# A change to a kernel

A Trainium2 kernel in Tile. Each change is traced through the code before it is run; then its result is given, and at the end why.

## The inputs

From the reference program:

~~~python
D_MODEL = 1024
BATCH = 1
SEQ = 2048
DEPTH = 1
HEAD_DIM = 64
FOX_HEADS = 8
SB_HEADS = 4
POOL_GROUPS = 4
POOL_WINDOWS = (2, 4, 8, 16)
POOL_GROUP_DIM = 64
FOX_W = FOX_HEADS * HEAD_DIM
SB_W = SB_HEADS * HEAD_DIM
POOL_W = POOL_GROUPS * POOL_GROUP_DIM
D_MIX = FOX_W + POOL_W + SB_W
Q_BLOCK = 128
EPS = 1e-6
NEG = -1e30
IN_SPLITS = (
    FOX_W, FOX_W, FOX_W, FOX_W,
    FOX_HEADS,
    POOL_W, POOL_W,
    SB_W, SB_W, SB_W, SB_W,
)
D_IN = sum(IN_SPLITS)
kernel_name = "hybrid_fox_pool_stickbreak_parallel_heads"
_drawn_inputs = setup_inputs
def setup_inputs(seed: int = 0) -> dict:
    key = jax.random.key(seed)
    ks = jax.random.split(key, 10)
    x = jax.random.normal(ks[0], (BATCH, SEQ, D_MODEL), jnp.float32)
    norm_g = 1.0 + 0.02 * jax.random.normal(ks[1], (DEPTH, D_MODEL), jnp.float32)
    w_in = jax.random.normal(ks[2], (DEPTH, D_MODEL, D_IN), jnp.float32) * D_MODEL ** -0.5
    b_f = jax.random.uniform(ks[3], (DEPTH, FOX_HEADS), jnp.float32, 1.0, 4.0)
    q_norm_g = 1.0 + 0.02 * jax.random.normal(ks[4], (DEPTH, HEAD_DIM), jnp.float32)
    k_norm_g = 1.0 + 0.02 * jax.random.normal(ks[5], (DEPTH, HEAD_DIM), jnp.float32)
    w_pool = jax.random.normal(ks[6], (DEPTH, POOL_GROUPS, POOL_GROUP_DIM, POOL_GROUP_DIM), jnp.float32) * POOL_GROUP_DIM ** -0.5
    pool_scale = 1.0 + 0.02 * jax.random.normal(ks[7], (DEPTH, POOL_W), jnp.float32)
    w_out = jax.random.normal(ks[8], (DEPTH, D_MIX, D_MODEL), jnp.float32) * D_MIX ** -0.5
    return {"x": x, "norm_g": norm_g, "w_in": w_in, "b_f": b_f, "q_norm_g": q_norm_g,
            "k_norm_g": k_norm_g, "w_pool": w_pool, "pool_scale": pool_scale, "w_out": w_out}
def setup_inputs(seed=0):
    import zlib
    import numpy as np
    out = dict(_drawn_inputs(seed))
    spreads = {}
    factors = {'norm_g': 5.034, 'q_norm_g': 8.0, 'k_norm_g': 8.0, 'pool_scale': 8.0}
    for name, (base, spread) in spreads.items():
        noise = np.random.default_rng([zlib.crc32(name.encode()), seed]).standard_normal(out[name].shape)
        drawn = base * np.exp(spread * noise) if base else spread * noise
        out[name] = __import__('jax').numpy.asarray(drawn.astype(out[name].dtype))
    for name, factor in factors.items():
        out[name] = (out[name] * factor).astype(out[name].dtype)
    return out
~~~

## The kernel

This version passes the check below.

~~~python
import math
from contextlib import ExitStack
import concourse.bass as bass
import concourse.tile as tile
from concourse import mybir
from concourse._compat import with_exitstack
from concourse.masks import make_identity
F32 = mybir.dt.float32
F16 = mybir.dt.float16
BF16 = mybir.dt.bfloat16
AF = mybir.ActivationFunctionType
ALU = mybir.AluOpType
AX = mybir.AxisListType
PSUM = bass.MemoryType.PSUM
DRAM = bass.MemoryType.DRAM
P = 128
KT = 8
D = 1024
HD = 64
NH = 4
EPS = 1e-6
HS = 1024.0
WS = 32768.0
QS = 4096.0
PS = 16384.0
BS = 1024.0
NEG = -2.0 ** 120
LB = 5
LEAD = 10
DEPTH = 3
TB = 5
PB = 5
FHIA = "sv"
FHIB = "v"
FLO = "gg"
SHI = "sv"
SLO = "gg"
SA = "v"
LX = 3
PAT = [9, 9, 10, 10, 11, 11, 12, 12, 13, 13, 14, 14, 15, 15, 15, 15]
XTRA = 32
LEAD0 = 8
LEADS = {}
VB = 5
GB = 1
XD = 8
HQ = "yyyyyyyy"
HF = 3
LAH = (1, 1, 1, 1, 1)
XB = 2
HPX = (0, 0, 0, 0, 0)
QB4 = "y"
QW = "y"
QPARK = "s"
QLX = "s"
QGAT = "s"
QCD = "g"
QSPR = "s"
QMIX = "y"
QOL = "s"
QOR = "s"
QOUT = "y"
PN = 4
MN = 2
ML = 1
OA = 1
IA = (1,)
IB = (0, 15)
IS = (0, 15)
IO = (0,)
M1 = 2
M2 = 1
M3 = 3
M4 = 1
HOOK = 3
X1 = 1
X0 = 2
PBK = 5
CU0 = 3
RO0 = 6
LTA = (16, 16, 20)
LTB = (16, 16, 20)
LTS = (10, 10, 10)
KB = 5
QB = 1
QNB = 1
QTB = 3
WINDOWS = (2, 4, 8, 16)
@with_exitstack
def hybrid(ctx: ExitStack, tc, xN, w_in, w_out, ng, b_f, qg, kg, w_pool, p_scale, bands, out):
    nc = tc.nc
    v, s, g, t, sy = nc.vector, nc.scalar, nc.gpsimd, nc.tensor, nc.sync
    S = xN.shape[0]
    NT = S // P
    CH = min(1024, S)
    const = ctx.enter_context(tc.tile_pool(name="const", bufs=1))
    wpl = ctx.enter_context(tc.tile_pool(name="wpl", bufs=KT))
    big = ctx.enter_context(tc.tile_pool(name="big", bufs=1))
    xp = ctx.enter_context(tc.tile_pool(name="xp", bufs=2))
    at = ctx.enter_context(tc.tile_pool(name="at", bufs=2))
    sm = ctx.enter_context(tc.tile_pool(name="sm", bufs=3))
    pj = ctx.enter_context(tc.tile_pool(name="pj", bufs=3, space=PSUM))
    ps = ctx.enter_context(tc.tile_pool(name="ps", bufs=2, space=PSUM))
    po = ctx.enter_context(tc.tile_pool(name="po", bufs=1, space=PSUM))
    def pick(pattern, k):
        return {"v": v, "g": g, "s": s}[pattern[k % len(pattern)]]
    def dq(k):
        return {"y": sy, "s": s, "g": g}[k]
    dr = ctx.enter_context(tc.tile_pool(name="dr", bufs=1, space=DRAM))
    mix = [dr.tile([P, D], F32, name=f"mix{j}", tag=f"mix{j}") for j in range(NT)]
    gat = [dr.tile([P, D], F32, name=f"gat{j}", tag=f"gat{j}") for j in range(NT)]
    xTd = [dr.tile([P, 2, KT, P], F16, name=f"xTd{j}", tag=f"xTd{j}") for j in range(NT)]
    cd = [dr.tile([8, P], F32, name=f"cd{j}", tag=f"cd{j}") for j in range(NT)]
    s.preload_act_table_set("natural_log_exp_and_others")
    ident = const.tile([P, P], F32, name="ident")
    make_identity(nc, ident)
    ones = const.tile([P, P], F32, name="ones")
    g.memset(ones, 1.0)
    tri = const.tile([P, P], F32, name="tri")
    g.affine_select(tri, ones, [[-1, P]], ALU.is_ge, 0.0, base=0, channel_multiplier=1)
    id16 = const.tile([P, P], BF16, name="id16")
    g.tensor_copy(id16, ident)
    zero = at.tile([P, P], BF16, name="zero", tag="oa")
    g.memset(zero, 0.0)
    cmask = const.tile([P, P], BF16, name="cmask")
    g.affine_select(cmask, zero, [[1, P]], ALU.is_ge, NEG, base=0, channel_multiplier=-1)
    ngt = const.tile([P, KT], F32, name="ngt")
    bft = const.tile([P, 8], F32, name="bft")
    qgt = const.tile([P, HD], F32, name="qgt")
    kgt = const.tile([P, HD], F32, name="kgt")
    gain = const.tile([P, HD], F32, name="gain")
    gmax = const.tile([P, 1], F32, name="gmax")
    ginv = const.tile([P, 1], F32, name="ginv")
    c1 = const.tile([P, 1], F32, name="c1")
    c1i = const.tile([P, 1], F32, name="c1i")
    def gains():
        v.tensor_tensor(gain, qgt, kgt, ALU.mult)
        v.tensor_reduce(gmax, gain, AX.X, ALU.max, apply_absolute_value=True)
        v.tensor_scalar(gmax, gmax, 1e-20, None, ALU.max, ALU.bypass)
        v.reciprocal(ginv, gmax)
        v.tensor_scalar(gain, gain, ginv[:, 0:1], None, ALU.mult, ALU.bypass)
        v.tensor_scalar(c1, gmax, 1.0 / (8.0 * QS * QS), None, ALU.mult, ALU.bypass)
        v.reciprocal(c1i, c1)
    tiny = const.tile([P, 1], F32, name="tiny")
    g.memset(tiny, 1e-30)
    nsum = const.tile([P, 8], F32, name="nsum")
    g.memset(nsum, 0.0)
    def rsqrt(y, a, n, tag):
        l_ = sm.tile([P, n], F32, name=f"l_{tag}", tag=f"rs{n}")
        s.activation(l_, a, AF.Ln)
        s.activation(y, l_, AF.Exp, scale=-0.5)
        q_ = sm.tile([P, n], F32, name=f"q_{tag}", tag=f"rs{n}")
        v.tensor_tensor(q_, y, y, ALU.mult)
        v.tensor_tensor(q_, q_, a, ALU.mult)
        v.tensor_scalar(q_, q_, -0.5, 1.5, ALU.mult, ALU.add)
        v.tensor_tensor(y, y, q_, ALU.mult)
    class Weights:
        def __init__(self, name, src, c0, widths, gains):
            self.name, self.src, self.c0, self.widths, self.gains = name, src, c0, widths, gains
            self.n = sum(widths)
            self.fa = const.tile([P, KT * len(widths)], F32, name=f"fa{name}")
            self.nf = KT * len(widths)
        def raw(self, kt, a, what):
            c = self.c0 + sum(self.widths[:a])
            wr = xp.tile([P, self.widths[a]], F32, name=f"{what}{self.name}_{kt}_{a}", tag="raw", bufs=LX)
            dq(QW).dma_start(wr, self.src[kt * P:(kt + 1) * P, c:c + self.widths[a]])
            return wr
        def measure(self, kt):
            for a, n in enumerate(self.widths):
                wr = self.raw(kt, a, "wm")
                junk = at.tile([P, n], BF16, name=f"jk{self.name}_{kt}_{a}", tag="pp", bufs=PB)
                acc = self.fa[:, a * KT + kt:a * KT + kt + 1]
                s.activation(junk, wr, AF.Square, scale=ngt[:, kt:kt + 1] if self.gains else 1.0, accum_out=acc)
        def scale(self):
            nm = self.name
            fs = sm.tile([P, 2], F32, name=f"fs{nm}", tag="fs", bufs=1)
            g.memset(fs, 0.0)
            v.tensor_reduce(fs[:, 0:1], self.fa[:, 0:self.nf], AX.X, ALU.add)
            pb = ps.tile([P, 1024], F32, name=f"pb{nm}", tag="sp")
            t.matmul(pb[:, 0:2], ones, fs, start=True, stop=True)
            sw = const.tile([P, 1], F32, name=f"sw{nm}")
            s.activation(sw, pb[:, 0:1], AF.Ln, bias=tiny[:, 0:1])
            s.activation(sw, sw, AF.Exp, scale=-0.5)
            v.tensor_scalar(sw, sw, WS, None, ALU.mult, ALU.bypass)
            iw = const.tile([P, 1], F32, name=f"iw{nm}")
            v.reciprocal(iw, sw)
            ks = const.tile([P, KT], F32, name=f"ks{nm}")
            if self.gains:
                v.tensor_scalar(iw, iw, 1.0 / HS, None, ALU.mult, ALU.bypass)
                v.tensor_scalar(ks, ngt, sw[:, 0:1], None, ALU.mult, ALU.bypass)
            else:
                v.tensor_copy(ks, sw.broadcast_to([P, KT]))
            self.ks, self.iw, self.sw = ks, iw, sw
        def load(self, into):
            self.w = []
            for kt in range(KT):
                row = []
                for a, n in enumerate(self.widths):
                    wr = self.raw(kt, a, "wr")
                    wt = into(kt, a)
                    sc = self.ks[:, kt:kt + 1]
                    s.activation(wt[:, 0, :], wr, AF.Copy, scale=sc)
                    v.scalar_tensor_tensor(wt[:, 1, :], wr, sc, wt[:, 0, :], ALU.mult, ALU.subtract)
                    row.append(wt)
                self.w.append(row)
                yield kt
        def slots(self, kt, a):
            if a:
                return const.tile([P, 2, self.widths[a]], F16, name=f"w{self.name}_{kt}_{a}")
            return wpl.tile([P, 2, self.widths[a]], F16, name=f"w{self.name}_{kt}", tag="w")
        def fetch(self, kt):
            n = self.widths[0]
            if kt == 0:
                self.held = big.tile([P, KT, n], F32, name="held", tag="aux")
                self.heldf = at.tile([P, KT, self.widths[1]], F32, name="heldf", tag="qn", bufs=QNB)
                s.dma_start(self.heldf, self.src[:, self.c0 + n:self.c0 + self.n].rearrange("(k p) c -> p k c", p=P))
                self.raw = lambda kt, a, what: self.heldf[:, kt] if a else self.held[:, kt]
            sy.dma_start(self.held[:, kt], self.src[kt * P:(kt + 1) * P, self.c0:self.c0 + n])
        def weigh(self, kt, eng):
            held = self.held[:, kt]
            junk = at.tile([P, self.widths[0]], BF16, name=f"jh_{kt}", tag="pp", bufs=PB)
            acc = self.fa[:, kt:kt + 1]
            if eng is s:
                s.activation(junk, held, AF.Square, scale=ngt[:, kt:kt + 1], accum_out=acc)
            else:
                v.tensor_tensor_reduce(junk, held, held, self.g2[:, kt:kt + 1], 0.0, ALU.mult, ALU.add, acc)
        def weigh_few(self):
            self.g2 = sm.tile([P, KT], F32, name="g2", tag="g2", bufs=1)
            v.tensor_tensor(self.g2, ngt, ngt, ALU.mult)
            jf = sm.tile([P, KT, 8], F32, name="jf", tag="jf", bufs=1)
            v.tensor_tensor(jf, self.heldf, ngt.unsqueeze(2).broadcast_to([P, KT, 8]), ALU.mult)
            v.tensor_tensor(jf, jf, jf, ALU.mult)
            v.tensor_reduce(self.fa[:, KT:KT + 1], jf, AX.XY, ALU.add)
    def project(psum, x, w, a, c0, n):
        for kt in range(KT):
            wt = w.w[kt][a]
            for i, (xa, wa) in enumerate(((0, 0), (0, 1), (1, 0))):
                t.matmul(psum, x[:, xa, kt, :], wt[:, wa, c0:c0 + n], start=(kt == 0 and i == 0), stop=(kt == KT - 1 and i == 2))
            yield
    def together(gens, extra=None):
        for kt in range(KT):
            if extra:
                next(extra)
            for gen in gens:
                next(gen)
                yield
    def pairs16(hi, lo, src, scale):
        s.activation(hi, src, AF.Copy, scale=scale)
        v.scalar_tensor_tensor(lo, src, scale, hi, ALU.mult, ALU.subtract)
    def rows_of(j):
        xn = xp.tile([P, D], F32, name=f"xn{j}", tag="raw", bufs=LX)
        sy.dma_start(xn, xN[j * P:(j + 1) * P, :])
        return xn
    def squares(j, xn):
        junk = at.tile([P, D], BF16, name=f"xj{j}", tag="pp", bufs=PB)
        ssq = sm.tile([P, 1], F32, name=f"ssq{j}", tag="ssq")
        s.activation(junk, xn, AF.Square, accum_out=ssq)
        return ssq
    def unit_of(j, ssq):
        v.tensor_scalar(ssq, ssq, 1.0 / D, EPS, ALU.mult, ALU.add)
        r = sm.tile([P, 1], F32, name=f"r{j}", tag="r")
        rsqrt(r, ssq, 1, f"x{j}")
        v.tensor_scalar(r, r, HS, None, ALU.mult, ALU.bypass)
        return r
    def make_x(j, rows=None):
        if rows is None:
            xn = rows_of(j)
            rows = xn, unit_of(j, squares(j, xn))
        xn, r = rows
        return transpose_rows(xn, r, f"x{j}", j)
    def transpose_rows(src, scale, tag, park=None):
        pp = at.tile([P, 2 * D], F16, name=f"pp{tag}", tag="pp", bufs=PB)
        pairs16(pp[:, 0:D], pp[:, D:2 * D], src, scale[:, 0:1])
        x = xp.tile([P, 2, KT, P], F16, name=f"xT{tag}", tag="xT", bufs=XB)
        sy.dma_start_transpose(x.rearrange("p a k t -> p (a k) t"), pp)
        if park is not None:
            keep_x(park, x)
        return x
    def keep_x(j, x):
        dq(QPARK).dma_start(xTd[j], x)
    def load_x(j, ph):
        x = xp.tile([P, 2, KT, P], F16, name=f"xT{ph}{j}", tag="xT", bufs=XB)
        dq(QLX).dma_start(x, xTd[j])
        return x
    def chunks(base):
        c0 = base
        while c0 < S:
            e = min(S, (c0 // CH + 1) * CH)
            yield c0, e
            c0 = e
    def scores(h, qT, Kc, c0, c1_, tag, mask):
        sp = ps.tile([P, 1024], F32, name=f"sp{tag}", tag="sp")
        off = c0 % CH
        b = c0
        while b < c1_:
            e = min(c1_, (b // 512 + 1) * 512)
            m_ = mask and b == c0
            for a in range(2):
                t.matmul(sp[:, b - c0 + off:e - c0 + off], qT[:, a * NH + h, :], Kc[b // 512][:, h, b % 512:b % 512 + e - b], start=(a == 0), stop=(a == 1 and not m_))
            if m_:
                t.matmul(sp[:, off:off + P], id16, cmask, start=False, stop=True)
            b = e
        return sp[:, off:off + c1_ - c0]
    def split_t(p32, n, tag, hi_eng, lo_eng):
        pp = at.tile([P, 2 * CH], F16, name=f"pp{tag}", tag="pp", bufs=PB)
        hi, lo = pp[:, 0:n], pp[:, n:2 * n]
        if hi_eng is s:
            s.copy(hi, p32)
        else:
            hi_eng.tensor_copy(hi, p32)
        lo_eng.tensor_tensor(lo, p32, hi, ALU.subtract)
        tt = at.tile([P, 2 * CH // P, P], F16, name=f"tt{tag}", tag="tt", bufs=TB)
        sy.dma_start_transpose(tt[:, :2 * n // P, :], pp[:, :2 * n])
        return tt
    def pv(o, h, parts, Vc):
        first = True
        for n_, (c0, c1_, tt) in enumerate(parts):
            nb = (c1_ - c0) // P
            for b in range(nb):
                jj = c0 // P + b
                vt = Vc[jj // 4][:, jj % 4, h, :]
                last = n_ == len(parts) - 1 and b == nb - 1
                t.matmul(o[:, 0:P], tt[:, b, :], vt, start=first, stop=False)
                t.matmul(o[:, 0:HD], tt[:, nb + b, :], vt[:, 0:HD], start=False, stop=last)
                first = False
    def heads(ap):
        return ap.rearrange("p (h d) -> p h d", h=NH)
    def stacks(tag, j, qsrc, ksrc, sc, Kc):
        qs = at.tile([P, 2, NH, P], F16, name=f"qs{tag}", tag="qs", bufs=QB)
        ks = at.tile([P, NH, P], F16, name=f"ks{tag}", tag="ks")
        qh, ql = qs[:, 0, :, 0:HD], qs[:, 0, :, HD:P]
        pairs16(ks[:, :, 0:HD], ks[:, :, HD:P], heads(ksrc), sc)
        pairs16(qh, ql, heads(qsrc), sc)
        v.tensor_copy(qs[:, 1, :, HD:P], qh)
        v.tensor_copy(qs[:, 1, :, 0:HD], ql)
        qT = at.tile([P, 2 * NH, P], F16, name=f"qT{tag}", tag="qT", bufs=QTB)
        if j % 4 == 3:
            Kc[j // 4] = big.tile([P, NH, 512], F16, name=f"K{tag}", tag="K", bufs=KB)
        o_ = (j % 4) * P
        sy.dma_start_transpose(Kc[j // 4][:, :, o_:o_ + P], ks.rearrange("p h d -> p (h d)"))
        sy.dma_start_transpose(qT, qs.rearrange("p a h d -> p (a h d)"))
        return qT
    def values(ph, i, j, Vc, src):
        if i % 4 == 0:
            Vc[j // 4] = big.tile([P, 4, NH, P], F16, name=f"V{ph}_{i}", tag="V", bufs=VB)
        vt = Vc[j // 4][:, j % 4, :, :]
        pairs16(vt[:, :, 0:HD], vt[:, :, HD:P], heads(src), 1.0 / WS)
    ring = [0]
    def keep_gate(ph, i, j, src, iw, c):
        if ph == "p" or ph == "s" and i > 2:
            gt = phases[3].spare(2 + ring[0] % 5)
            ring[0] += 1
        else:
            gt = at.tile([P, 256], F32, name=f"gt{ph}_{i}", tag="gt", bufs=GB)
        s.activation(gt, src, AF.Copy, scale=iw[:, 0:1])
        dq(QGAT).dma_start(gat[j][:, c:c + 256], gt)
    class Fox:
        def __init__(self, ph, w, cols):
            self.ph, self.w, self.cols = ph, w, cols
            self.first = ph == "a"
            self.col = 0 if self.first else 256
            self.Vc = {}
            self.ctx = {}
            self.late = None
        def start(self):
            ph = self.ph
            self.Kc = {}
            self.negc = big.tile([P, NH, S], F32, name=f"negc{ph}", tag="aux")
            iw = self.w.iw
            self.i2 = const.tile([P, 1], F32, name=f"i2{ph}")
            v.tensor_scalar(self.i2, iw, iw[:, 0:1], 1.0 / HD, ALU.mult, ALU.mult)
            self.iq = const.tile([P, 1], F32, name=f"iq{ph}")
            v.tensor_scalar(self.iq, iw, QS, None, ALU.mult, ALU.bypass)
            self.iv = const.tile([P, 1], F32, name=f"iv{ph}")
            v.tensor_scalar(self.iv, iw, WS, None, ALU.mult, ALU.bypass)
        def x(self, i):
            j = NT - 1 - i
            return make_x(j) if self.first else load_x(j, self.ph)
        def forget(self, i, j, x, cff):
            pf = pj.tile([P, 512], F32, name=f"pf{i}", tag="pj")
            for _ in project(pf[:, 0:8], x, self.w, 1, cff, 8):
                pass
            return pf, self.logs(i, pf)
        def logs(self, i, pf, scale=None):
            u = sm.tile([P, 8], F32, name=f"u{i}", tag="u")
            v.scalar_tensor_tensor(u, pf[:, 0:8], (self.w.iw if scale is None else scale)[:, 0:1], bft, ALU.mult, ALU.add)
            e = sm.tile([P, 8], F32, name=f"e{i}", tag="e")
            s.activation(e, u, AF.Abs)
            s.activation(e, e, AF.Exp, scale=-1.0)
            w1 = sm.tile([P, 8], F32, name=f"w1{i}", tag="w1")
            v.tensor_scalar(w1, e, 1.0, None, ALU.add, ALU.bypass)
            lw = sm.tile([P, 8], F32, name=f"lw{i}", tag="lw")
            s.activation(lw, w1, AF.Ln)
            v.scalar_tensor_tensor(w1, w1, 1.0, e, ALU.subtract, ALU.subtract)
            v.tensor_tensor(lw, lw, w1, ALU.subtract)
            v.tensor_scalar(u, u, -1.0, 0.0, ALU.mult, ALU.max)
            nl = sm.tile([P, 8], F32, name=f"nl{i}", tag="nl")
            v.tensor_tensor(nl, lw, u, ALU.add)
            v.tensor_scalar(nl, nl, c1i[:, 0:1], None, ALU.mult, ALU.bypass)
            return nl
        def cumulate(self, i, j, pf, nl):
            t.matmul(pf[:, 64:72], tri, nl, start=True, stop=False)
            t.matmul(pf[:, 64:72], ones, nsum, start=False, stop=True)
            v.tensor_tensor(nsum, nsum, nl, ALU.add)
            cn = sm.tile([P, 8], F32, name=f"cn{i}", tag="cn")
            v.tensor_copy(cn, pf[:, 64:72])
            return pf, cn
        def rows(self, i, j, pf, cn):
            t.transpose(pf[0:8, 128:256], cn, ident)
            cr = sm.tile([8, P], F32, name=f"cr{i}", tag="cr")
            v.tensor_copy(cr, pf[0:8, 128:256])
            dq(QCD).dma_start(cd[j], cr)
        def begin(self, xn):
            self.pf0 = po.tile([P, 512], F32, name="pf0", tag="o")
            self.both = ps.tile([P, 1024], F32, name="pqkv0", tag="sp")
            xt = ps.tile([P, 1024], F32, name="xt0", tag="sp")
            for kt in range(KT):
                t.transpose(xt[:, kt * P:(kt + 1) * P], xn[:, kt * P:(kt + 1) * P], ident)
            self.xg = at.tile([P, KT, P], F32, name="xg0", tag="tt", bufs=TB)
            v.tensor_tensor(self.xg, xt.rearrange("p (k b) -> p k b", k=KT), ngt.unsqueeze(2).broadcast_to([P, KT, P]), ALU.mult)
        def direct(self, kt):
            w = self.w
            edge = dict(start=kt == 0, stop=kt == KT - 1)
            t.matmul(self.pf0[:, 0:8], self.xg[:, kt], w.heldf[:, kt], **edge)
            for c in (0, 512):
                t.matmul(self.both[:, c:c + 512], self.xg[:, kt], w.held[:, kt, c:c + 512], **edge)
        def rescale(self, r):
            rr = sm.tile([P, 1], F32, name="r0", tag="r0", bufs=1)
            v.tensor_scalar(rr, r, 1.0 / HS, None, ALU.mult, ALU.bypass)
            f0 = sm.tile([P, 1], F32, name="f0", tag="f0", bufs=1)
            v.tensor_scalar(f0, r, self.w.sw[:, 0:1], None, ALU.mult, ALU.bypass)
            self.qkv0 = at.tile([P, 1024], F32, name="qkv0", tag="L", bufs=LB)
            s.activation(self.qkv0[:, 0:512], self.both[:, 0:512], AF.Copy, scale=f0[:, 0:1])
            s.activation(self.qkv0[:, 512:1024], self.both[:, 512:1024], AF.Copy, scale=f0[:, 0:1])
            self.late = (self.pf0, self.logs(0, self.pf0, rr), 0)
        def opened(self):
            j = NT - 1
            pqk, pvg = self.qkv0[:, 0:512], self.qkv0[:, 512:1024]
            self.ctx[0] = self.normed(0, j, pqk)
            values(self.ph, 0, j, self.Vc, pvg[:, 0:256])
            keep_gate(self.ph, 0, j, pvg[:, 256:512], self.w.iw, 0)
        def belated(self, n):
            if self.late and n == CU0:
                pf, nl, i = self.late
                self.pfc = self.cumulate(i, NT - 1 - i, pf, nl)
            elif self.late and n == RO0:
                i = self.late[2]
                self.rows(i, NT - 1 - i, *self.pfc)
                self.spread(NT - 1 - i)
                self.late = None
        def spread(self, j):
            h0 = 0 if self.first else NH
            blk = slice(j * P, (j + 1) * P)
            dq(QSPR).dma_start(self.negc[:, :, blk], cd[j][h0:h0 + NH, :].partition_broadcast(P))
        def proj(self, i, x):
            ph, w = self.ph, self.w
            j = NT - 1 - i
            cq, cv, cff = self.cols
            h0 = 0 if self.first else NH
            if self.first and i == 0:
                for _ in range(16):
                    yield
                return
            pqk = pj.tile([P, 512], F32, name=f"pqk{ph}_{i}", tag="pj")
            if i in (IA if self.first else IB):
                pvg = pj.tile([P, 512], F32, name=f"pvg{ph}_{i}", tag="pj")
                extra = None
                if cff is not None:
                    pf = pj.tile([P, 512], F32, name=f"pf{i}", tag="pj")
                    extra = project(pf[:, 0:8], x, w, 1, cff, 8)
                n = 0
                for _ in together([project(pqk, x, w, 0, cq, 512), project(pvg, x, w, 0, cv, 512)], extra):
                    n += 1
                    self.belated(n)
                    yield
                if cff is not None:
                    nl = self.logs(i, pf)
                    self.late = (pf, nl, i)
                self.ctx[i] = self.normed(i, j, pqk)
                if cff is None:
                    self.spread(j)
                values(ph, i, j, self.Vc, pvg[:, 0:256])
                keep_gate(ph, i, j, pvg[:, 256:512], w.iw, h0 * HD)
                return
            if cff is not None:
                pf, nl = self.forget(i, j, x, cff)
            n = 0
            for _ in project(pqk, x, w, 0, cq, 512):
                n += 1
                self.belated(n)
                yield
            if cff is not None:
                pf, cn = self.cumulate(i, j, pf, nl)
            qT = self.normed(i, j, pqk)
            pvg = pj.tile([P, 512], F32, name=f"pvg{ph}_{i}", tag="pj")
            n = 0
            for _ in project(pvg, x, w, 0, cv, 512):
                n += 1
                if n == 3 and cff is not None:
                    self.rows(i, j, pf, cn)
                yield
            self.spread(j)
            values(ph, i, j, self.Vc, pvg[:, 0:256])
            keep_gate(ph, i, j, pvg[:, 256:512], w.iw, h0 * HD)
            self.ctx[i] = qT
        def normed(self, i, j, pqk):
            ph = self.ph
            qn = at.tile([P, 512], F32, name=f"qn{ph}_{i}", tag="qn", bufs=QNB)
            s.activation(qn, pqk, AF.Square)
            ss = sm.tile([P, 8], F32, name=f"ss{ph}_{i}", tag="ss")
            v.tensor_reduce(ss, qn.rearrange("p (h d) -> p h d", d=HD), AX.X, ALU.add)
            v.tensor_scalar(ss, ss, self.i2[:, 0:1], EPS, ALU.mult, ALU.add)
            f = sm.tile([P, 8], F32, name=f"f{ph}_{i}", tag="f")
            rsqrt(f, ss, 8, f"qk{ph}_{i}")
            v.tensor_scalar(f, f, self.iq[:, 0:1], None, ALU.mult, ALU.bypass)
            v.tensor_tensor(qn.rearrange("p (h d) -> p h d", d=HD), pqk.rearrange("p (h d) -> p h d", d=HD),
                            f.unsqueeze(2).broadcast_to([P, 2 * NH, HD]), ALU.mult)
            g.tensor_tensor(heads(qn[:, 256:512]), heads(qn[:, 256:512]), gain.unsqueeze(1).broadcast_to([P, NH, HD]), ALU.mult)
            return stacks(f"{ph}_{i}", j, qn[:, 0:256], qn[:, 256:512], 1.0, self.Kc)
        def qk(self, i, h):
            ph, negc = self.ph, self.negc
            j = NT - 1 - i
            qT = self.ctx[i]
            cs = list(chunks(j * P))
            n_ = len(cs)
            mm = sm.tile([P, 2], F32, name=f"mm{ph}_{i}_{h}", tag="mm")
            ls = []
            for a, (c0, c1_) in enumerate(cs):
                tag = f"{ph}_{i}_{h}_{a}"
                sp = scores(h, qT, self.Kc, c0, c1_, tag, a == 0)
                lt = at.tile([P, CH], F32, name=f"L{tag}", tag="L", bufs=LB)
                lt = lt[:, :c1_ - c0]
                v.tensor_tensor_reduce(lt, sp, negc[:, h, c0:c1_], c1[:, 0:1], 4 * NEG if a == 0 else mm[:, a - 1:a],
                                       ALU.add, ALU.max, mm[:, a:a + 1])
                ls.append(lt)
            nm = sm.tile([P, 1], F32, name=f"nm{ph}_{i}_{h}", tag="nm")
            v.tensor_scalar(nm, mm[:, n_ - 1:n_], -1.0, math.log(PS), ALU.mult, ALU.add)
            la = sm.tile([P, 2], F32, name=f"la{ph}_{i}_{h}", tag="la")
            parts = []
            for a, (c0, c1_) in enumerate(cs):
                s.activation(ls[a], ls[a], AF.Exp, bias=nm[:, 0:1], accum_out=la[:, a:a + 1])
                tt = split_t(ls[a], c1_ - c0, f"{ph}_{i}_{h}_{a}", pick(FHIA if ph == "a" else FHIB, h + a), pick(FLO, h + a))
                parts.append((c0, c1_, tt))
            if n_ == 2:
                v.tensor_tensor(la[:, 0:1], la[:, 0:1], la[:, 1:2], ALU.add)
            rl = sm.tile([P, 1], F32, name=f"rl{ph}_{i}_{h}", tag="rl", bufs=6)
            v.reciprocal(rl, la[:, 0:1])
            v.tensor_tensor(rl, rl, self.iv, ALU.mult)
            return parts, rl
        def pv(self, i, h, parts, rl):
            j = NT - 1 - i
            if h == 0:
                self.om = at.tile([P, 256], F32, name=f"om{self.ph}_{i}", tag="om")
            self.finish(self.om, h, parts, rl, f"{self.ph}_{i}_{h}")
            if h == NH - 1:
                c = self.col
                dq(QMIX).dma_start(mix[j][:, c:c + 256], self.om)
        def finish(self, om, h, parts, scale, tag):
            o = po.tile([P, 512], F32, name=f"o{tag}", tag="o")
            pv(o, h, parts, self.Vc)
            oa = at.tile([P, HD], F32, name=f"oa{tag}", tag="oa")
            s.activation(oa, o[:, 0:HD], AF.Copy, scale=scale[:, 0:1])
            v.scalar_tensor_tensor(om[:, h * HD:(h + 1) * HD], o[:, HD:P], scale[:, 0:1], oa, ALU.mult, ALU.add)
    class Stick(Fox):
        def __init__(self, w):
            self.ph, self.w = "s", w
            self.Vc, self.ctx, self.late = {}, {}, None
            self.first = False
            self.col = 768
        def start(self):
            iw = self.w.iw
            self.Kc = {}
            self.c2 = const.tile([P, 1], F32, name="c2")
            v.tensor_scalar(self.c2, iw, iw[:, 0:1], WS * WS / 8.0, ALU.mult, ALU.mult)
            self.nc2 = const.tile([P, 1], F32, name="nc2")
            v.tensor_scalar(self.nc2, self.c2, -1.0, None, ALU.mult, ALU.bypass)
            self.io = const.tile([P, 1], F32, name="io")
            v.tensor_scalar(self.io, iw, WS / PS, None, ALU.mult, ALU.bypass)
        def proj(self, i, x):
            w = self.w
            j = NT - 1 - i
            pqk = pj.tile([P, 512], F32, name=f"pqks_{i}", tag="pj")
            if i in IS:
                pvg = pj.tile([P, 512], F32, name=f"pvgs_{i}", tag="pj")
                yield from together([project(pqk, x, w, 0, 0, 512), project(pvg, x, w, 0, 512, 512)])
            else:
                yield from project(pqk, x, w, 0, 0, 512)
            qT = stacks(f"s_{i}", j, pqk[:, 0:256], pqk[:, 256:512], 1.0 / WS, self.Kc)
            if i not in IS:
                pvg = pj.tile([P, 512], F32, name=f"pvgs_{i}", tag="pj")
                yield from project(pvg, x, w, 0, 512, 512)
            values("s", i, j, self.Vc, pvg[:, 0:256])
            keep_gate("s", i, j, pvg[:, 256:512], w.iw, 768)
            self.ctx[i] = qT
        def qk(self, i, h):
            j = NT - 1 - i
            qT = self.ctx[i]
            parts = []
            rprev = None
            for a, (c0, c1_) in enumerate(chunks(j * P)):
                tag = f"s_{i}_{h}_{a}"
                n = c1_ - c0
                sp = scores(h, qT, self.Kc, c0, c1_, tag, False)
                beta = at.tile([P, CH], F32, name=f"be{tag}", tag="L", bufs=LB)
                s.activation(beta[:, :n], sp, AF.Sigmoid, scale=self.c2[:, 0:1])
                rr = at.tile([P, CH + 1], F32, name=f"rr{tag}", tag="L", bufs=LB)
                gg = rr[:, 1:n + 1]
                s.activation(gg, sp, AF.Sigmoid, scale=self.nc2[:, 0:1])
                if a == 0:
                    g.affine_select(beta[:, 0:P], beta[:, 0:P], [[1, P]], ALU.is_gt, 0.0, base=0, channel_multiplier=-1)
                    g.affine_select(gg[:, 0:P], gg[:, 0:P], [[1, P]], ALU.is_gt, 1.0, base=0, channel_multiplier=-1)
                if rprev is None:
                    g.memset(rr[:, 0:1], PS)
                    init = PS
                else:
                    g.tensor_copy(rr[:, 0:1], rprev)
                    init = rprev
                v.tensor_tensor_scan(gg, gg, gg, init, ALU.mult, ALU.bypass)
                rprev = rr[:, n:n + 1]
                pick(SA, h + a).tensor_tensor(beta[:, :n], beta[:, :n], rr[:, 0:n], ALU.mult)
                tt = split_t(beta[:, :n], n, tag, pick(SHI, h + a), pick(SLO, h + a))
                parts.append((c0, c1_, tt))
            return parts, self.io
    class Pool:
        ph = "p"
        def __init__(self, w):
            self.w = w
            self.px = {}
        def x(self, i):
            return load_x(NT - 1 - i, "p")
        def fetch(self):
            self.bt = self.aux[:, 8192:10240].rearrange("p (a k b) -> p a k b", a=4, k=4)
            self.wpt = self.aux[:, 10240:10752].bitcast(F32).rearrange("p (a b) -> p a b", a=2)
            self.pst = self.aux[:, 10752:11264].bitcast(F32)
            dq(QB4).dma_start(self.aux[:, 8192:10240].rearrange("p (a b) -> p a b", a=16), bands)
            dq(QB4).dma_start(self.wpt, w_pool)
            dq(QB4).dma_start(self.pst, p_scale.partition_broadcast(P))
        def start(self):
            iw = self.w.iw
            v.tensor_scalar(self.pst, self.pst, iw[:, 0:1], WS / BS, ALU.mult, ALU.mult)
        def proj(self, i, x):
            w = self.w
            j = NT - 1 - i
            pp = pj.tile([P, 512], F32, name=f"pp_{i}", tag="pj")
            n = 0
            for _ in project(pp, x, w, 0, 0, 512):
                n += 1
                if n == PN and i > 0:
                    self.pool(i - 1)
                elif n == MN and i > ML:
                    self.mixp(i - 1 - ML)
                yield
            o_ = 11264 + 512 * (i % 3)
            pxh, pxl = self.aux[:, o_:o_ + 256], self.aux[:, o_ + 256:o_ + 512]
            pairs16(pxh, pxl, pp[:, 0:256], 1.0 / WS)
            keep_gate("p", i, j, pp[:, 256:512], w.iw, 512)
            self.px[i] = (pxh, pxl)
        def spare(self, k):
            o_ = 12800 + 512 * k
            return self.aux[:, o_:o_ + 512].bitcast(F32)
        def pool(self, i):
            pxh, pxl = self.px[i]
            if i:
                prh, prl = self.px[i - 1]
                terms = ((pxh, 0), (pxl, 0), (prh, 1), (prl, 1))
            else:
                terms = ((pxh, 2), (pxl, 2), (pxh, 3))
            pw = pj.tile([P, 512], F32, name=f"pw_{i}", tag="pj")
            for k in range(4):
                o_ = (k % 2) * HD
                dst = pw[o_:o_ + HD, (k // 2) * P:(k // 2) * P + P]
                kc = slice(k * HD, (k + 1) * HD)
                for n, (px, b) in enumerate(terms):
                    t.matmul(dst, px[:, kc], self.bt[:, b, k, :], start=n == 0, stop=n == len(terms) - 1)
            s.copy(self.spare(i % 2), pw[:, 0:256])
        def mixp(self, i):
            j = NT - 1 - i
            pws = self.spare(i % 2)
            py = pj.tile([P, 512], F32, name=f"py_{i}", tag="pj")
            for k in range(2):
                t.matmul(py[:, k * P:(k + 1) * P], pws[:, k * P:(k + 1) * P], self.wpt[:, k, :], start=True, stop=True)
            ym = at.tile([P, 256], F32, name=f"ym_{i}", tag="om")
            v.tensor_tensor(ym, py[:, 0:256], self.pst, ALU.mult)
            dq(QMIX).dma_start(mix[j][:, 512:768], ym)
    class Out:
        ph = "o"
        def __init__(self, w):
            self.w = w
            self.sc = {}
        def start(self):
            pass
        def x(self, i):
            j = NT - 1 - i
            mt = xp.tile([P, D], F32, name=f"mt_{i}", tag="raw", bufs=LX)
            dq(QOL).dma_start(mt, mix[j])
            gt = at.tile([P, D], F32, name=f"go_{i}", tag="L", bufs=LB)
            dq(QOL).dma_start(gt, gat[j])
            sg = at.tile([P, D], F32, name=f"sg_{i}", tag="L", bufs=LB)
            s.activation(sg, gt, AF.Sigmoid)
            g.tensor_tensor(mt, mt, gt, ALU.mult)
            mx = sm.tile([P, 1], F32, name=f"mx_{i}", tag="mx")
            v.tensor_tensor(mt, mt, sg, ALU.mult)
            v.tensor_reduce(mx, mt, AX.X, ALU.max, apply_absolute_value=True)
            v.tensor_scalar(mx, mx, 1e-30, None, ALU.max, ALU.bypass)
            inv = sm.tile([P, 1], F32, name=f"inv_{i}", tag="inv")
            v.reciprocal(inv, mx)
            v.tensor_scalar(inv, inv, WS, None, ALU.mult, ALU.bypass)
            un = sm.tile([P, 1], F32, name=f"un_{i}", tag="un", bufs=4)
            v.reciprocal(un, inv)
            v.tensor_tensor(un, un, self.w.iw, ALU.mult)
            self.sc[i] = un
            return transpose_rows(mt, inv, f"m{i}")
        def proj(self, i, x):
            j = NT - 1 - i
            xn = at.tile([P, D], F32, name=f"xr_{i}", tag="L", bufs=LB)
            dq(QOR).dma_start(xn, xN[j * P:(j + 1) * P, :])
            un = self.sc.pop(i)
            if i in IO:
                prs = [pj.tile([P, 512], F32, name=f"pr_{i}_{k}", tag="pj") for k in range(2)]
                yield from together([project(prs[k], x, self.w, 0, k * 512, 512) for k in range(2)])
            for k in range(2):
                if i in IO:
                    pr = prs[k]
                else:
                    pr = pj.tile([P, 512], F32, name=f"pr_{i}_{k}", tag="pj")
                    yield from project(pr, x, self.w, 0, k * 512, 512)
                c = slice(k * 512, (k + 1) * 512)
                v.scalar_tensor_tensor(xn[:, c], pr, un[:, 0:1], xn[:, c], ALU.mult, ALU.add)
            dq(QOUT).dma_start(out[j * P:(j + 1) * P, :], xn)
    ws = [Weights("a", w_in, 0, [1024, 8], True), Weights("b", w_in, 1032, [1024], True),
          Weights("s", w_in, 2056, [1024], True),
          Weights("p", w_in, 3080, [512], True), Weights("o", w_out, 0, [1024], False)]
    phases = [Fox("a", ws[0], (0, 512, 0)), Fox("b", ws[1], (0, 512, None)), Stick(ws[2]), Pool(ws[3]), Out(ws[4])]
    def load_weights(n):
        w = ws[n]
        if n == 3:
            aux = big.tile([P, 16384], F16, name="auxp", tag="aux")
            phases[3].aux = aux
            wp = aux[:, 0:8192].rearrange("p (k a n) -> p k a n", k=KT, a=2)
            for _ in w.load(lambda kt, a: wp[:, kt]):
                pass
            phases[3].fetch()
        else:
            for _ in w.load(w.slots):
                pass
    NA = 3
    SEG = (16, 16, 16, 8, 16)
    units = [(n, i) for n in range(2) for i in range(NT)]
    for i in range(NT):
        units.append((2, i))
        units += [(3, p) for p in range(NT) if PAT[p] == i * 16 // NT]
    units += [(4, i) for i in range(NT)]
    at_seg = [0]
    for n, i in units:
        at_seg.append(at_seg[-1] + SEG[n])
    xs = {}
    made = [0]
    def need_x(u):
        while made[0] <= min(u, len(units) - 1):
            n, i = units[made[0]]
            with tc.high_priority(offset=HPX[n]):
                xs[made[0]] = phases[n].x(i)
            made[0] += 1
    def tail():
        if ML:
            phases[3].mixp(NT - 2)
        yield
        phases[3].pool(NT - 1)
        yield
        yield
        phases[3].mixp(NT - 1)
        yield
    def with_tail(gen):
        tl = tail()
        for n, _ in enumerate(gen):
            if n % 3 == 1:
                next(tl, 0)
            yield
    def projections():
        for u, (n, i) in enumerate(units):
            need_x(u + (2 if units[u + 2:u + 3] == [(4, 0)] and OA else LAH[n]))
            if i == 0 and n:
                phases[n].start()
            gen = phases[n].proj(i, xs.pop(u))
            yield from with_tail(gen) if (n, i) == (4, 0) else gen
            if i == NT - 1 and n < 3:
                load_weights((1, 2, 4)[n])
            if n == 2 and i == 1:
                load_weights(3)
    def opening():
        w, ph = ws[0], phases[0]
        w.nf = KT + 1
        last, prev = NT - 1, NT - 2
        with tc.manual_schedule():
            x0 = rows_of(last)
            s.dma_start(ngt, ng)
            for kt in range(KT):
                w.fetch(kt)
                if kt == X1:
                    x1 = rows_of(prev)
            s.dma_start(bft, b_f.partition_broadcast(P))
            s.dma_start(qgt, qg.partition_broadcast(P))
            s.dma_start(kgt, kg.partition_broadcast(P))
            s0 = squares(last, x0)
            ph.begin(x0)
            w.weigh(0, s)
            w.weigh_few()
            r0 = unit_of(last, s0)
            w.weigh(1, s)
            s1 = squares(prev, x1)
            w.weigh(2, v)
            w.weigh(3, s)
            r1 = unit_of(prev, s1)
            w.weigh(4, v)
            xs[1] = transpose_rows(x1, r1, f"x{prev}")
            w.weigh(5, s)
            w.weigh(6, v)
            w.weigh(7, s)
            gains()
            for kt in range(KT):
                if kt == PBK:
                    w.scale()
                ph.direct(kt)
            if PBK == KT:
                w.scale()
            ph.start()
            for kt in w.load(w.slots):
                if kt == HOOK:
                    ph.rescale(r0)
        ph.opened()
        keep_x(prev, xs[1])
        xs[0] = make_x(last, (x0, r0))
        made[0] = 2
    stream = projections()
    done = [0]
    def advance(k):
        while done[0] <= k:
            if next(stream, 0) == 0:
                done[0] = 1 << 30
                return
            done[0] += 1
    pending = []
    def drain(n):
        while len(pending) > n:
            ph_, i_, h_, parts, sc = pending.pop(0)
            ph_.pv(i_, h_, parts, sc)
    plan = [(n, i) for n in range(NA) for i in range(NT)]
    done_at = [at_seg[units.index(u) + 1] for u in plan]
    goal = [done_at[min(k + 1, len(plan) - 1)] + LEADS.get(k, (LTA, LTB, LTS)[k // NT][k % NT - NT] if k % NT >= NT - 3 else LEAD) for k in range(len(plan))]
    goal[-1] = at_seg[units.index((4, 0))] + XTRA
    jobs = {}
    for m, (n, i0) in enumerate(((0, M1), (1, M2), (1, M3), (2, M4)), 1):
        for kt in range(KT + 1):
            jobs.setdefault((n, min(NT - 1, i0 + kt + 2 * (kt == KT))), []).append((m, kt))
    with tc.manual_schedule(engines={mybir.EngineType.PE}):
        opening()
        for k, (n, i) in enumerate(plan):
            ph = phases[n]
            base = max(done_at[k], goal[k - 1] if k else done_at[0] + LEAD0)
            advance(base)
            for h in range(NH):
                pending.append((ph, i, h, *ph.qk(i, h)))
                advance(base + (goal[k] - base) * (h + 1) // NH)
                drain(DEPTH)
            ph.ctx.pop(i)
            for m, kt in jobs.get((n, i), ()):
                if kt < KT:
                    ws[m].measure(kt)
                else:
                    ws[m].scale()
        while pending:
            advance(done[0] + XD)
            drain(len(pending) - 1)
        advance(at_seg[-1])
def _bands():
    import numpy as np
    cur, prev, first = (np.zeros((P, 4, P), np.float32) for _ in range(3))
    for k, w in enumerate(WINDOWS):
        for q in range(P):
            cur[q:min(P, q + w), k, q] = 1.0 / w
            prev[:max(0, q + w - P), k, q] = 1.0 / w
            n = min(P - q, w)
            first[q:q + n, k, q] = np.float32(1.0) / np.float32(n)
            cur[q, k, q] -= 1.0
            first[q, k, q] -= 1.0
    cur, prev, first = cur * np.float32(BS), prev * np.float32(BS), first * np.float32(BS)
    hi = first.astype(np.float16)
    lo = (first - hi.astype(np.float32)).astype(np.float16)
    return np.concatenate([cur.astype(np.float16), prev.astype(np.float16), hi, lo], axis=1)
def _columns():
    import numpy as np
    r = np.arange
    fq, fk, fv, fg, ff = (r(0, 512), r(512, 1024), r(1024, 1536), r(1536, 2048), r(2048, 2056))
    px, pg = r(2056, 2312), r(2312, 2568)
    sb = r(2568, 3592)
    a, b = slice(0, 256), slice(256, 512)
    return np.concatenate([fq[a], fk[a], fv[a], fg[a], ff, fq[b], fk[b], fv[b], fg[b], sb, px, pg])
def kernel(**inputs):
    import numpy as np
    import concourse.bacc as bacc
    from concourse.bass_utils import run_bass_kernel_spmd
    a = {k: np.asarray(x) for k, x in inputs.items()}
    S = a["x"].shape[1]
    w_pool = np.zeros((P, 2, P), np.float32)
    for k in range(4):
        o_ = k % 2 * HD
        w_pool[o_:o_ + HD, k // 2, o_:o_ + HD] = a["w_pool"][0][k]
    arrays = {
        "xN": a["x"][0, ::-1],
        "w_in": a["w_in"][0][:, _columns()],
        "w_out": a["w_out"][0],
        "ng": a["norm_g"][0].reshape(KT, P).T,
        "b_f": a["b_f"][0],
        "qg": a["q_norm_g"][0],
        "kg": a["k_norm_g"][0],
        "w_pool": w_pool,
        "p_scale": a["pool_scale"][0],
        "bands": _bands(),
    }
    nc = bacc.Bacc("TRN2", target_bir_lowering=False, num_devices=1)
    feed, args = {}, []
    for name, arr in arrays.items():
        arr = np.ascontiguousarray(arr)
        feed[f"in_{name}_dram"] = arr
        args.append(nc.dram_tensor(f"in_{name}_dram", arr.shape, mybir.dt.from_np(arr.dtype), kind="ExternalInput").ap())
    args.append(nc.dram_tensor("out_0_dram", (S, D), F32, kind="ExternalOutput").ap())
    with tile.TileContext(nc) as tc:
        hybrid(tc, *args)
    r = run_bass_kernel_spmd(nc, [feed], core_ids=[0])
    return r.results[0]["out_0_dram"][::-1].reshape(1, S, D)
~~~

## The check

Each version is built for the chip and then run in the instruction-level simulator with its race detector on. The run must end, and the outputs must be finite and agree with the reference within bounds. A version can fail by a data race, a semaphore race, a deadlock, NaN or inf, wrong values, a read of memory that it has not written, or a refusal by the build. The simulator fills memory that was never written with NaN and refuses most reads of bytes that still belong to an earlier tile. Tile gives a tile its slot at its first write; tiles of one tag take their slots in the order in which the code first writes them, while other ready work may be reordered; a deadlock over slots is found when the kernel is built.

## Change 1, to the kernel above

~~~diff
--- before.py
+++ after.py
@@ -39,7 +39,7 @@
 LX = 3
 PAT = [9, 9, 10, 10, 11, 11, 12, 12, 13, 13, 14, 14, 15, 15, 15, 15]
 XTRA = 32
-LEAD0 = 8
+LEAD0 = 11
 LEADS = {}
 VB = 5
 GB = 1
@@ -72,12 +72,13 @@
 M2 = 1
 M3 = 3
 M4 = 1
-HOOK = 3
+HOOK = 4
+HOOK2 = 7
 X1 = 1
 X0 = 2
 PBK = 5
-CU0 = 3
-RO0 = 6
+CU0 = 5
+RO0 = 9
 LTA = (16, 16, 20)
 LTB = (16, 16, 20)
 LTS = (10, 10, 10)
@@ -212,13 +213,13 @@
             n = self.widths[0]
             if kt == 0:
                 self.held = big.tile([P, KT, n], F32, name="held", tag="aux")
-                self.heldf = at.tile([P, KT, self.widths[1]], F32, name="heldf", tag="qn", bufs=QNB)
+                self.heldf = sm.tile([P, KT, self.widths[1]], F32, name="heldf", tag="heldf", bufs=1)
                 s.dma_start(self.heldf, self.src[:, self.c0 + n:self.c0 + self.n].rearrange("(k p) c -> p k c", p=P))
                 self.raw = lambda kt, a, what: self.heldf[:, kt] if a else self.held[:, kt]
             sy.dma_start(self.held[:, kt], self.src[kt * P:(kt + 1) * P, self.c0:self.c0 + n])
         def weigh(self, kt, eng):
             held = self.held[:, kt]
-            junk = at.tile([P, self.widths[0]], BF16, name=f"jh_{kt}", tag="pp", bufs=PB)
+            junk = at.tile([P, self.widths[0]], BF16, name=f"jh_{kt}", tag="L", bufs=LB) if eng is s else at.tile([P, self.widths[0]], BF16, name=f"jh_{kt}", tag="pp", bufs=PB)
             acc = self.fa[:, kt:kt + 1]
             if eng is s:
                 s.activation(junk, held, AF.Square, scale=ngt[:, kt:kt + 1], accum_out=acc)
@@ -227,7 +228,7 @@
         def weigh_few(self):
             self.g2 = sm.tile([P, KT], F32, name="g2", tag="g2", bufs=1)
             v.tensor_tensor(self.g2, ngt, ngt, ALU.mult)
-            jf = sm.tile([P, KT, 8], F32, name="jf", tag="jf", bufs=1)
+            jf = at.tile([P, KT, 8], F32, name="jf", tag="oa")
             v.tensor_tensor(jf, self.heldf, ngt.unsqueeze(2).broadcast_to([P, KT, 8]), ALU.mult)
             v.tensor_tensor(jf, jf, jf, ALU.mult)
             v.tensor_reduce(self.fa[:, KT:KT + 1], jf, AX.XY, ALU.add)
@@ -365,14 +366,17 @@
         def start(self):
             ph = self.ph
             self.Kc = {}
-            self.negc = big.tile([P, NH, S], F32, name=f"negc{ph}", tag="aux")
             iw = self.w.iw
+            if not self.first:
+                self.room()
             self.i2 = const.tile([P, 1], F32, name=f"i2{ph}")
             v.tensor_scalar(self.i2, iw, iw[:, 0:1], 1.0 / HD, ALU.mult, ALU.mult)
             self.iq = const.tile([P, 1], F32, name=f"iq{ph}")
             v.tensor_scalar(self.iq, iw, QS, None, ALU.mult, ALU.bypass)
             self.iv = const.tile([P, 1], F32, name=f"iv{ph}")
             v.tensor_scalar(self.iv, iw, WS, None, ALU.mult, ALU.bypass)
+        def room(self):
+            self.negc = big.tile([P, NH, S], F32, name=f"negc{self.ph}", tag="aux")
         def x(self, i):
             j = NT - 1 - i
             return make_x(j) if self.first else load_x(j, self.ph)
@@ -808,6 +812,7 @@
             r0 = unit_of(last, s0)
             w.weigh(1, s)
             s1 = squares(prev, x1)
+            gains()
             w.weigh(2, v)
             w.weigh(3, s)
             r1 = unit_of(prev, s1)
@@ -816,7 +821,6 @@
             w.weigh(5, s)
             w.weigh(6, v)
             w.weigh(7, s)
-            gains()
             for kt in range(KT):
                 if kt == PBK:
                     w.scale()
@@ -827,10 +831,12 @@
             for kt in w.load(w.slots):
                 if kt == HOOK:
                     ph.rescale(r0)
-        ph.opened()
-        keep_x(prev, xs[1])
-        xs[0] = make_x(last, (x0, r0))
-        made[0] = 2
+                    ph.opened()
+                if kt == HOOK2:
+                    keep_x(prev, xs[1])
+                    xs[0] = make_x(last, (x0, r0))
+                    made[0] = 2
+        ph.room()
     stream = projections()
     done = [0]
     def advance(k):
~~~

### Trace

1. The diff in its order.
   - `LEAD0` goes from 8 to 11: how far projections run before the first scores.
   - `HOOK` goes from 3 to 4 and `HOOK2 = 7` is new: places inside the weight loop.
   - `CU0` goes from 3 to 5 and `RO0` from 6 to 9: the counts at which `belated` acts.
   - `heldf` leaves at/"qn" (one slot) for its own tag in `sm`.
   - `weigh`: junk on ScalarE moves from tag "pp" to "L".
   - `jf` moves from its own tag to "oa".
   - `negc` for phase a is created by `room()` after the opening instead of in `start()`.
   - `gains()` moves before `w.weigh(2, v)`.
   - `opened()`, `keep_x` and `make_x(last)` move into the load loop, inside the manual schedule.

2. Tag "oa": `zero` is 128 BF16, 256 bytes; `jf` is 8*8*4 = 256 bytes; `oa` is 64 F32, 256 bytes. Two slots exist. `zero` is last read by the `cmask` select and `jf` by its reduce, both before any `finish`. This closes with no growth.

3. `heldf`: does the earlier `normed` need its memory? `opened()` at kt = 4 writes `qn`, while `load` still reads `heldf[:, kt]` for kt = 5, 6 and 7. With one "qn" slot that would have been a cycle. The new tag "heldf" with `bufs=1`, 8*8*4 = 256 bytes, separates them.

4. Tag "L" has 5 slots. ScalarE junks are kt = 0, 1, 3, 5, 7, five tiles, each written once and never read. `qkv0` is the sixth and takes a freed slot at kt = 4 of the load, long after. Its size, 4 KiB, equals that of the CH-wide F32 tiles. In the opening, tag "pp" loses those five users and keeps `xj`, `jh_2`, `jh_4`, `jh_6` and the `pp` pairs, each last used before the next needs it.

5. Does `opened()` at kt = 4 find its inputs? `rescale(r0)` runs just before and writes `qkv0` and `late`. `self.i2`, `self.iq` and `self.iv` come from `ph.start()`, before the loop. `gain`, `c1` and `c1i` come from `gains()`, now earlier; it reads `qgt` and `kgt`, whose DMAs are issued before `s0 = squares(last, x0)`. `w.iw` is made by `w.scale()` at kt = 5 of the direct loop. `Kc` is set in `start()`, and 15 % 4 == 3 creates the K tile. All inputs are written under the names read.

6. `make_x(last)` at kt = 7 reads `x0`, still one of three "raw" slots, with `x1` in another; the load uses `held`, not "raw". `xT` has two slots, for `xs[1]` and `xs[0]`. No wait loops back.

7. `negc` in tag "aux" (one slot): `held` is last read by `load` at kt = 7, and `negca` is first written by `spread` in the stream, later. Sizes agree: 8*1024*4 = 4*2048*4 = 32768 bytes. So the slot passes from `held` to `negca`, whose contents must all come from `spread`.

8. Now the counts of `belated`. Unit (0,0) yields 16 bare times. Unit (0,1) has i = 1 in `IA = (1,)`, so it runs `together` over two generators: 8*2 = 16 trips, n = 1..16. With `late` for i = 0, n = 5 cumulates, and n = 9 runs `rows` and `spread(15)` and clears `late`. Block 15 of `negc` is written.
   The first scores come after `advance(27)`, that is 28 `next` calls: 16 for unit 0 and 12 for unit 1. So n = 12 has been reached, beyond 9, and `qk(0, h)` finds its block. With `LEAD0 = 11` this one closes.

9. At the end of unit 1, `cff` is 0, so `self.late = (pf, nl, i)` with i = 1. Who writes block 14? Unit (0,2) has i = 2, not in `IA`. It goes through:
   `for _ in project(pqk, x, w, 0, cq, 512): n += 1; self.belated(n)`.
   `project` yields once for each of `range(KT)`, so n runs 1..8. At n = 5, `elif`-free first branch: `cumulate(1, 14, ...)`. At n = 8 the loop ends. `n == RO0` asks for 9, which this loop never gives. In the old version 6 lay inside 1..8.

10. Does a later unit supply it? The second loop, over `pvg`, only calls `self.rows(i, j, pf, cn)` at n == 3 for the unit's own i; it does not call `belated`. Unit 3 again has n = 1..8, and `self.late` is still set, so `cumulate(1, ...)` runs again at n = 5. The same happens through unit 15. `self.spread(j)` at the end of each such unit writes only its own block, j = 13 for i = 2. Phase b is another object with `late = None`. Thus neither `cd[14]` nor `negc[:, :, 1792:1920]` of phase a is ever written.

11. Who reads it? `qk(1, h)` has j = 14, chunk c0 = 1792 to 2048 (inside one CH chunk of 1024), and executes `v.tensor_tensor_reduce(lt, sp, negc[:, h, c0:c1_], ...)`. The first 128 columns were never written as `negca`; their bytes were last written as `held`, the earlier tile of "aux". Every later q tile reads them too. This is on every schedule.

12. A second effect: `nsum` gains the logs of i = 1 once per unit 2..15, fourteen times instead of once, so the later cumulative sums are wrong as well. That would show as wrong values if the run got that far.

13. Can the stale `late` make a slot cycle first? `pf` of unit 1 stays in "pj" through unit 15, leaving two slots. Unit 3 needs `pf3` and `pqk3`; `pvg3` is first written after `normed` has read `pqk3`. Two slots suffice when taken from a free pool. `nl` of unit 1 likewise keeps one of three "nl" slots, with two left for one live tile at a time. Program order contains no circular wait, so no deadlock follows.

14. Weighing: the tag moves and the early `opened()` all close. The certain fault is `RO0 = 9` against a loop of 8 trips in unit 2, which leaves block 14 of `negca` unwritten and read by `qk(1, 0)`, before the doubled sums could be compared with anything. The forecast is a refused read of bytes not written in that tile; a slot deadlock at build is the lesser possibility.

Verdict before the run: it reads memory that it has not written, or goes out of bounds (chance of passing: 3 in 100).

### Result

The version read memory that it had not written, or went out of bounds.

~~~text
RuntimeError: Attempt to read data for sbuf tensor negca_439 (id: 99) accessed memory that's potentially conflicting with
  - held_191 (line 215, id: 29)
~~~

## Trying a fix

Steps 9 to 11 found it: `negca_439` (id 99) is read where block 14 was never spread, so its bytes still belong to `held_191` (id 29), created at line 215. The fault is `RO0 = 9`; unit 2 needs a value from 6 to 8, above `CU0 = 5`.

~~~diff
--- before.py
+++ after.py
@@ -79,5 +79,5 @@
 PBK = 5
 CU0 = 5
-RO0 = 9
+RO0 = 8
 LTA = (16, 16, 20)
 LTB = (16, 16, 20)
~~~

At n = 8 unit 2 runs `rows` and `spread(14)` and clears `late`, so `nsum` gains the logs of i = 1 once. That is call 40 of the stream; `qk(1, 0)` follows `advance(42)`, which makes 43 calls. Unit 1 spreads block 15 at call 24, before the 28 calls ahead of `qk(0, 0)`. `pf1`, `pf2` and `pqk2` fit the three `pj` slots. The remaining risk is a fault of the early `opened()` that the refused read hid. Chance of passing: 90 in 100.

The patched version passed the check.

The run confirms that `RO0 = 8` removes the refused read, and that the early `opened()` hid no fault the check can see; the patched version was not run on a chip. The patch cures the fault, since `spread(14)` now runs. It gives up one count of the later `RO0`. Calling `belated` in the `pvg` loop too, with its own count carried on, is another place; no run tested it.

## Why change 1 failed

A count compared with a loop counter must lie within the trips of each loop that has to trigger it; here it must also come after `CU0`. The rule comes from the kernel's code. Before the change `RO0 = 6` kept it, inside the 8 trips of the `pqk` loop. A chip (not run) would be harmed: old `held` weights enter the logits.

The trace in hindsight. The trace's forecast was right, and steps 9 to 11 decided it. The second fault, that of step 12, is absent from the patched version, since `late` clears at n = 8 of unit 2; its effect in the failing version was not run to the end. The result settles the deadlock doubt of step 13: the build finished, and the run reached the read.

To carry over. When a change moves a trigger count that is compared with a loop counter, as `RO0` is, compare it with the shortest loop that has to trigger it (8 trips here, not 16), and check which block stays unwritten when the trigger is missed.
